# A change to a kernel

A Trainium2 kernel in raw Bass. Each change is traced through the code before it is run; then its result is given, and at the end why.

## The inputs

From the reference program:

~~~python
D_MODEL = 1024
BATCH = 1
SEQ = 256
DEPTH = 1
CHUNK = 64
CONV_WIDTH = 1024
CONV_K = 3
SSM_WIDTH = 512
SSM_GROUP = 16
SSM_GROUPS = SSM_WIDTH // SSM_GROUP
SSM_STATE = 64
DT_MIN = 1e-3
DT_MAX = 1e-1
N_BRANCHES = 2
IN_COLS = 3 * CONV_WIDTH + SSM_WIDTH + N_BRANCHES * D_MODEL
N_EXPERT_GROUPS = 4
EXPERTS_PER_GROUP = 8
N_EXPERTS = N_EXPERT_GROUPS * EXPERTS_PER_GROUP
EXPERT_FF = 512
TOP_K_INNER = 2
EPS = 1e-6
kernel_name = "hybrid_conv_s5_hiermoe_block"
_drawn_inputs = setup_inputs
def setup_inputs(seed: int = 0) -> dict:
    key = jax.random.key(seed)
    ks = jax.random.split(key, 24)
    f32 = jnp.float32
    nrm = lambda k, shape, scale: jax.random.normal(k, shape, f32) * scale
    L_, D = DEPTH, D_MODEL
    G, N, H = SSM_GROUPS, SSM_STATE, SSM_GROUP
    return {
        "x": nrm(ks[0], (BATCH, SEQ, D), 1.0),
        "norm_mix": 1.0 + nrm(ks[1], (L_, D), 0.01),
        "w_in": nrm(ks[2], (L_, D, IN_COLS), D ** -0.5),
        "conv_w": nrm(ks[3], (L_, CONV_K, 1, CONV_WIDTH), CONV_K ** -0.5),
        "conv_b": nrm(ks[4], (L_, CONV_WIDTH), 0.01),
        "w_conv_out": nrm(ks[5], (L_, CONV_WIDTH, D), CONV_WIDTH ** -0.5),
        "ssm_a_re": -0.5 + nrm(ks[6], (L_, G, N), 0.01),
        "ssm_a_im": jnp.pi * jnp.arange(N, dtype=f32)[None, None, :] + nrm(ks[7], (L_, G, N), 0.01),
        "ssm_log_dt": jax.random.uniform(ks[8], (L_, G), f32, math.log(DT_MIN), math.log(DT_MAX)),
        "ssm_b_re": nrm(ks[9], (L_, G, N, H), (2 * H) ** -0.5),
        "ssm_b_im": nrm(ks[10], (L_, G, N, H), (2 * H) ** -0.5),
        "ssm_c_re": nrm(ks[11], (L_, G, H, N), (2 * N) ** -0.5),
        "ssm_c_im": nrm(ks[12], (L_, G, H, N), (2 * N) ** -0.5),
        "ssm_d": nrm(ks[13], (L_, SSM_WIDTH), 1.0),
        "w_glu_a": nrm(ks[14], (L_, SSM_WIDTH, D), SSM_WIDTH ** -0.5),
        "w_glu_b": nrm(ks[15], (L_, SSM_WIDTH, D), SSM_WIDTH ** -0.5),
        "gate_bias": nrm(ks[16], (L_, N_BRANCHES, D), 0.01),
        "w_o": nrm(ks[17], (L_, D, D), D ** -0.5),
        "norm_ffn": 1.0 + nrm(ks[18], (L_, D), 0.01),
        "w_route_group": nrm(ks[19], (L_, D, N_EXPERT_GROUPS), D ** -0.5),
        "b_route_group": nrm(ks[20], (L_, N_EXPERT_GROUPS), 0.01),
        "w_route_expert": nrm(ks[21], (L_, D, N_EXPERTS), D ** -0.5),
        "b_route_expert": nrm(ks[22], (L_, N_EXPERTS), 0.01),
        "w_gate": nrm(jax.random.fold_in(ks[23], 0), (L_, N_EXPERTS, D, EXPERT_FF), D ** -0.5),
        "w_up": nrm(jax.random.fold_in(ks[23], 1), (L_, N_EXPERTS, D, EXPERT_FF), D ** -0.5),
        "w_down": nrm(jax.random.fold_in(ks[23], 2), (L_, N_EXPERTS, EXPERT_FF, D), EXPERT_FF ** -0.5),
        "norm_final": 1.0 + nrm(jax.random.fold_in(ks[23], 3), (D,), 0.01),
    }
def setup_inputs(seed=0):
    import zlib
    import numpy as np
    out = dict(_drawn_inputs(seed))
    spreads = {}
    factors = {'conv_b': 3.541,
     'ssm_a_re': 64.0,
     'ssm_log_dt': 16.452,
     'ssm_b_re': 25.32,
     'ssm_b_im': 17.075,
     'ssm_c_im': 12.059,
     'gate_bias': 8.0,
     'norm_ffn': 2.712,
     'b_route_group': 3.612,
     'b_route_expert': 8.0,
     'norm_final': 34.49,
     'ssm_a_im': 4.196,
     'ssm_c_re': 8.0}
    for name, (base, spread) in spreads.items():
        noise = np.random.default_rng([zlib.crc32(name.encode()), seed]).standard_normal(out[name].shape)
        drawn = base * np.exp(spread * noise) if base else spread * noise
        out[name] = __import__('jax').numpy.asarray(drawn.astype(out[name].dtype))
    for name, factor in factors.items():
        out[name] = (out[name] * factor).astype(out[name].dtype)
    return out
~~~

## The kernel

This version passes the check below. Parts that the changes do not touch are left out, as marked.

~~~python
from contextlib import ExitStack
import concourse.bass as bass
from concourse import mybir
D = 1024
T = 256
P = 128
KD = D // P
TB = T // P
SSM = 512
YB = SSM // P
GROUPS, STATE, GH = 32, 64, 16
ST = GROUPS * STATE // P
NEG, EG, NE = 4, 8, 32
FF = 512
KF = FF // P
EPS = 1e-6
UNIT = 4096
# ... lines 18 to 23 left out
PACK = P // SLOTS
PACKS = NE // PACK
# ... lines 26 to 38 left out
PI_HI, PI_MID = 6.28125, 0.0019350051879882812
PI_LO = TWO_PI - PI_HI - PI_MID
ROUNDER = 12582912.0
# ... lines 42 to 49 stand in the diff
def mixer_schedule():
    mains = []
    for j in range(KD):
# ... lines 53 to 64 left out
    for g, main in enumerate(mains):
# ... lines 66 to 70 left out
def block_kernel(nc, x_in, x_columns, columns, mix, s5_b, s5_c, norm_ffn, route_w, route_b, first, last_rows, last_halves,
# ... lines 72 to 80 left out
    with ctx:
        def sb(name, shape, dt=f32):
            return ctx.enter_context(nc.sbuf_tensor(name, shape, dt))
        def sem(name):
            return ctx.enter_context(nc.semaphore(name))
        ring = sb("ring", [P, RING, UNIT])
        cols = sb("cols", [P, N_COLS])
        ident = sb("ident", [P, P])
# ... lines 89 to 95 left out
        stat = sb("stat", [P, 12])
        halfneg = sb("halfneg", [P, 2])
        minus_one = sb("minus_one", [P, TB])
        wr = sb("wr", [P, KD, NEG + NE])
        br = sb("br", [P, NEG + NE])
# ... lines 101 to 120 left out
        hT = x_region(TB * D, KD, T)
        x_sb = x_region(0, TB, D)
# ... lines 123 to 132 left out
        h2_region = region("h2_region", TB * D)
        zb = h2_region(0, 2, ST, 2 * GH)
        zc = h2_region(D, 2, YB, 2, STATE)
        s_first = h2_region(0, 4, 2, T)
        h2 = h2_region(0, TB, KD, P)
        o_sb = h2_region(0, TB, D)
# ... lines 139 to 141 left out
        mixed = m_region(0, KD, T)
        z_region = region("z_region", KD * T)
        bld = z_region(0, 2, ST, GH)
        btmp = z_region(512, 4, ST, GH)
# ... lines 146 to 151 stand in the diff
        act_sb = z_region(1536, KF, P)
        uT = late_region(KD * T, YB, T)
        g_ffn = late_region(KD * T, D)
        yT = late_region(KD * T + D, YB, T)
        extra3 = late_region(0, UNIT)
        conv_region = region("conv_region", 8 * T + 8)
        xs = conv_region(0, 2, T)
        v_sb = conv_region(2 * T, 2, T + 2)
        ct = conv_region(4 * T + 4, 2, T)
        gate = conv_region(6 * T + 4, 2, T)
# ... lines 162 to 168 stand in the diff
        weight = conv_region(1792, TB, NE)
        rank = conv_region(1856, TB, NE)
        over_no = conv_region(1920, SLOTS)
# ... lines 172 to 181 left out
        bank = [ctx.enter_context(nc.psum_tensor(f"bank{i}", [P, 512], f32)) for i in range(8)]
        loaded = [sem(f"loaded{i}") for i in range(RING)]
        extra_in = [sem(f"extra_in{i}") for i in range(4)]
        units_used = sem("units_used")
# ... lines 186 to 190 left out
        route_in = sem("route_in")
        ffn_in = sem("ffn_in")
# ... lines 193 to 199 left out
        sumsq = sem("sumsq")
        meansq = sem("meansq")
# ... lines 202 to 206 left out
        square_psum = sem("square_psum")
        diag_ready = sem("diag_ready")
        row_psum = sem("row_psum")
# ... lines 210 to 217 stand in the diff
        rho_ready = sem("rho_ready")
        angle_ready = sem("angle_ready")
        sines_ready = sem("sines_ready")
# ... lines 221 to 242 left out
        glu_psum = sem("glu_psum")
        glu_sig = sem("glu_sig")
# ... lines 245 to 256 stand in the diff
        weight_ready = sem("weight_ready")
        expin_ready = sem("expin_ready")
# ... lines 259 to 287 left out
        left_ready = sem("left_ready")
# ... lines 289 to 299 left out
        def mix_slot(u):
            return ring[:, u % MIX_RING, :]
# ... lines 302 to 304 left out
            return max(u for u in range(MIX_UNITS) if u % MIX_RING == slot)
        def mix_loaded(eng, u):
# ... lines 307 to 319 stand in the diff
        def gate_bank(what, n):
            return conv_bank(KD - 2) if what == "gb" and n + GATE_LAG >= KD else ACT_BANK
        def co_bank(n):
            return CO_BANKS[n % len(CO_BANKS)]
        def scaled_half(b, h):
            half = slice(512 * h, 512 * h + 512)
            return (h2[:, b, :, 64 * h:64 * h + 64].rearrange("p k q -> p q k"),
                    x_sb[:, b, half].rearrange("p (q k) -> p q k", k=KD),
                    g_ffn[:, half].rearrange("p (q k) -> p q k", k=KD))
        GATHER_PARTS, GATHER_BANKS = ((0, 1), (2, 3, 4), (5, 6, 7)), (4, 6, 7)
        def gathered(part):
            ks = GATHER_PARTS[part]
            return (xT[:, ks[0]:ks[-1] + 1, :],
                    bank[GATHER_BANKS[part]][:, 0:len(ks) * P].rearrange("p (k s) -> p k s", k=len(ks)))
# ... lines 334 to 338 left out
        def _(sp):
            sp.dma_start(cols[:], columns[:]).then_inc(cols_in, 16)
# ... lines 341 to 343 left out
            for c in range(U_PIECES):
                sp.dma_start(x_raw[:, 2 * c:2 * c + 2, :].rearrange("p k t -> p (k t)"), x_columns[c]).then_inc(x_cols_in[c], 16)
# ... lines 346 to 349 left out
            for u in range(1, MIX_UNITS):
                if u == 1:
                    sp.dma_start(bld.rearrange("p i t h -> p (i t h)"), s5_b[:]).then_inc(b_in, 16)
                    sp.dma_start(cld.rearrange("p i b n -> p (i b n)"), s5_c[:]).then_inc(c_in, 16)
                if u == 5:
                    sp.dma_start(wr.rearrange("p k n -> p (k n)"), route_w[:]).then_inc(route_in, 16)
                    sp.dma_start(br[:], route_b[:]).then_inc(route_in, 16)
                if u >= MIX_RING:
                    sp.wait_ge(units_used, u - MIX_RING + 1)
                sp.dma_start(mix_slot(u), mix[u]).then_inc(loaded[u % MIX_RING], 16)
# ... lines 360 to 362 left out
            def expert_source(pk, what, part):
                if what == "pair":
                    return first[part]
                if what == "rows":
                    return first[8 + part] if pk == 0 else last_rows[part]
# ... lines 368 to 371 left out
            def load_expert_unit(v):
                dst, landed = slots[slot_of(v)]
                src = expert_source(*UNITS[v])
                if v >= len(SLOT_ORDER):
                    sp.wait_ge(expert_units, v - len(SLOT_ORDER) + 1)
                elif slot_of(v) == RING + 2:
                    sp.wait_ge(residual_psum, 1)
# ... lines 379 to 386 stand in the diff
                    sp.wait_ge(units_used, last_mix_unit(slot_of(v)) + 1)
                sp.dma_start(dst[:, 0:src.shape[1]], src).then_inc(landed, 16)
            def over_load():
                with sp.Fori(1, ROUNDS) as rnd:
                    with sp.If(most_r > rnd * SLOTS):
                        with sp.Fori(0, PACKS) as it:
                            base = ((rnd - 1) * PACKS + it + 1) * PACK_UNITS
                            sp.wait_ge(over_units, base)
                            for w in range(PACK_UNITS):
                                e = w % PACK
                                view, landed = ((gate_v, over_gate), (up_v, over_up), (down_v, over_down))[w // PACK]
                                if w == 2 * PACK:
                                    sp.wait_ge(over_units, base + PACK)
                                sp.dma_start(slots[w % (2 * PACK)][0].rearrange("p (e n) -> p e n", e=1),
                                             view[:, bass.ds(it * PACK + e, 1), :]).then_inc(landed, 16)
            sp.wait_ge(s_ready, ST)
            sp.wait_ge(q_used, ST)
# ... lines 404 to 406 left out
            sp.wait_ge(most_ready, 1)
            most_r = sp.value_load(most[0:1, 0:1], min_val=0, max_val=T)
            with sp.If(most_r > SLOTS):
                sp.wait_ge(expert_units, before_last)
                over_load()
                sp.wait_ge(over_done, 1)
            for v in range(before_last, len(UNITS)):
                load_expert_unit(v)
            for b in range(TB):
                sp.wait_ge(out_dve, b + 1)
                sp.wait_ge(out_act, b + 1)
                sp.dma_start(out[0, b * P:(b + 1) * P, :], o_sb[:, b, :]).then_inc(stored, 16)
            sp.wait_ge(stored, 16 * TB)
        @block.gpsimd
        def _(pool):
# ... lines 422 to 434 left out
            nc.gpsimd.tensor_tensor(dt_t[:], eul[:], cols[:, R_LOGDT:R_LOGDT + ST], ALU.pow).then_inc(dt_ready, 1)
# ... lines 436 to 445 left out
            pool.wait_ge(meansq, 1)
            nc.gpsimd.tensor_tensor(stat[:, 4:6], stat[:, 2:4], halfneg[:], ALU.pow).then_inc(rstd, 1)
# ... lines 448 to 453 left out
            def state_sums(t):
                s, sp = state(t), sprod[:, t % 2]
                pool.wait_ge(q_ready, t + 1)
                nc.gpsimd.tensor_tensor(s[:, 0, :], s[:, 0, :], sp[:, 1, :], ALU.subtract)
                nc.gpsimd.tensor_tensor(s[:, 1, :], s[:, 1, :], sp[:, 0, :], ALU.add).then_inc(s_ready, 1)
            for t in range(ST):
                state_sums(t)
            def route_weights():
                pool.wait_ge(exp_ready, 2)
                link(nc.gpsimd.tensor_scalar(rs[:, 10, :], rs[:, 9, :], 1.0, None, ALU.add))
# ... lines 464 to 466 left out
                link(nc.gpsimd.tensor_tensor(rs[:, 14, :], rs[:, 13, :], rs[:, 9, :], ALU.mult))
                pool.wait_ge(member_ready, 1)
# ... lines 469 to 483 stand in the diff
            steps = [0]
            def link(ins):
# ... lines 486 to 489 left out
            for k in range(KD):
                if k % 2 == 0:
                    act.wait_ge(x_cols_in[k // 2], 16)
                nc.scalar.activation(h_raw[:, k, :], x_raw[:, k, :], ACT.Copy,
                                     scale=cols[:, R_GMIX + k:R_GMIX + k + 1]).then_inc(h_raw_ready, 1)
# ... lines 495 to 498 left out
            nc.scalar.activation(rstd_row, bank[0][:, 0:T], ACT.Copy).then_inc(row_ready, 1)
            act.wait_ge(bt_psum, 1)
            for i in range(2):
                ins = nc.scalar.activation(BT[:, :, i, :], bank[4 + i][:].rearrange("p (b n) -> p b n", b=YB), ACT.Copy)
            ins.then_inc(bt_ready, 1)
            def main(what, n):
                if what == "x":
# ... lines 506 to 508 left out
                    nc.scalar.activation(xs[:, n % 2, :], bank[ACT_BANK][:, 0:T], ACT.Copy).then_inc(xs_ready, 1)
                elif what == "ga":
                    act.wait_ge(ga_psum, n + 1)
                    nc.scalar.activation(mixed[:, n, :], bank[gate_bank("ga", n)][:, 0:T], ACT.Sigmoid,
                                         bias=cols[:, R_GATEB + n:R_GATEB + n + 1]).then_inc(ga_ready, 1)
                elif what == "gb":
                    act.wait_ge(gb_psum, n + 1)
                    nc.scalar.activation(gate_b[:, n, :], bank[gate_bank("gb", n)][:, 0:T], ACT.Sigmoid,
                                         bias=cols[:, R_GATEB + KD + n:R_GATEB + KD + n + 1]).then_inc(gb_ready, 1)
# ... lines 518 to 525 left out
            for b in range(TB):
                act.dma_start(x_sb[:, b, :], x_in[0, b * P:(b + 1) * P, :]).then_inc(x_in_s[b], 16)
            act.dma_start(g_ffn, norm_ffn.to_broadcast([P, D])).then_inc(ffn_in, 16)
            for n in range(KD):
                act.wait_ge(glu_psum, 2 * n + 1)
# ... lines 531 to 547 stand in the diff
                if n == 0:
                    ins = nc.scalar.activation(rt[:, :, 1, 0:NEG], rt[:, :, 0, 0:NEG], ACT.Exp)
                else:
                    ins = nc.scalar.activation(rs[:, 9, :], rs[:, 8, :], ACT.Exp)
                ins.then_inc(exp_ready, 1)
            def expert_pack(o, done, gate_used):
                for part in range(2):
                    if part == 1:
                        act.wait_ge(wselT_psum[o], done)
                        nc.scalar.activation(wselT, bank[5][:, 0:TB * P].rearrange("p (b t) -> p b t", b=TB),
                                             ACT.Copy).then_inc(wselT_ready[o], 1)
                    act.wait_ge(gather_psum[o], done * 3 - 2 + part)
                    nc.scalar.activation(*gathered(part), ACT.Copy).then_inc(xT_act[o], 1)
# ... lines 561 to 563 left out
                nc.scalar.activation(actT, bank[4][:].rearrange("p (c s) -> p c s", c=KF),
                                     ACT.Copy).then_inc(actT_ready[o], 1)
                act.wait_ge(down_psum[o], done * 2 - 1)
                nc.scalar.activation(y_sb[:, 0:512], bank[6][:], ACT.Copy).then_inc(y_act[o], 1)
# ... lines 568 to 575 left out
            for pk in range(PACKS - 1):
                expert_pack(0, pk + 1, gate_used(pk))
                if pk == 0:
                    act.dma_start(g_fin[0:1, :], norm_final.unsqueeze(0)).then_inc(fin_in, 16)
                if pk == 1:
                    for h in range(2):
                        act.wait_ge(fin_psum, h + 1)
                        nc.scalar.activation(g_fin[:, 512 * h:512 * h + 512], bank[4 + h][:], ACT.Copy).then_inc(fin_ready, 1)
# ... lines 584 to 590 left out
            def square(b, h):
                i = 2 * b + h
                nc.scalar.activation(junk[:, i], bank[i][:], ACT.Square, accum_out=stat[:, 6 + i:7 + i]).then_inc(sumsq, 1)
# ... lines 594 to 602 left out
            for b in range(TB):
                act.wait_ge(rstd, 3 + b)
                nc.scalar.activation(o_sb[:, b, 0:512], o_sb[:, b, 0:512], ACT.Copy, scale=stat[:, 4 + b:5 + b]).then_inc(out_act, 1)
        @block.vector
        def _(dve):
            steps = [0]
            def link(ins):
                steps[0] += 1
# ... lines 611 to 618 stand in the diff
                V.tensor_scalar(stat[:, 2 + b:3 + b], stat[:, 7 + 2 * b:8 + 2 * b], 1.0 / D, stat[:, b:b + 1],
                                ALU.mult, ALU.add).then_inc(meansq, 1)
            for piece in range(U_PIECES):
# ... lines 622 to 624 left out
                if piece >= 1:
                    dve.wait_ge(square_step, 2 * piece)
                    V.tensor_tensor(square_sum, squares[:, 0] if piece == 1 else square_sum, squares[:, piece], ALU.add)\
# ... lines 628 to 630 left out
            are, aim = cols[:, R_ARE:R_ARE + ST], cols[:, R_AIM:R_AIM + ST]
# ... lines 632 to 635 left out
            link(V.tensor_scalar(c(7), c(3), 1.0 / TWO_PI, ROUNDER, ALU.mult, ALU.add))
# ... lines 637 to 641 left out
            V.tensor_scalar(stat[:, 2:4], bank[1][:, 0:TB], 1.0 / D, EPS, ALU.mult, ALU.add).then_inc(meansq, 1)
# ... lines 643 to 676 left out
            for piece in range(U_PIECES):
                V.tensor_tensor(hT[:, 2 * piece:2 * piece + 2, :], h_raw[:, 2 * piece:2 * piece + 2, :],
                                rstd_row.unsqueeze(1).to_broadcast([P, 2, T]), ALU.mult).then_inc(hT_ready, 2)
# ... lines 680 to 739 left out
            def rotations(b):
# ... lines 741 to 749 left out
                V.tensor_tensor(o[1], o[1], tmp, ALU.add).then_inc(rot_ready, 1)
# ... lines 751 to 782 left out
            def y_pre(b):
                dve.wait_ge(q_used, 4 * b + 4)
                V.scalar_tensor_tensor(yT[:, b, :], uT[:, b, :], cols[:, R_SSMD + b:R_SSMD + b + 1],
                                       bank[Y_BANK][:, 0:T], ALU.mult, ALU.add).then_inc(ypre_ready, 1)
            def main(what, n):
                if what == "c" and n > 0:
                    conv(n)
                elif what == "co":
                    dve.wait_ge(ya_psum, n + 1)
                    dve.wait_ge(ga_ready, n + 1)
                    V.tensor_tensor(mixed[:, n, :], bank[co_bank(n)][:, 0:T], mixed[:, n, :], ALU.mult).then_inc(ya_ready, 1)
            for what, n in SCHEDULE:
                if what == "step":
                    s5_step(n)
                elif what == "ypre":
# ... lines 798 to 802 left out
            for n in range(KD):
                dve.wait_ge(glu_sig, n + 1)
                dve.wait_ge(glu_psum, 2 * n + 2)
                link(V.tensor_tensor(xs[:, 0, :], bank[2 * (n % 2) + 1][:, 0:T], gate[:, n % 2, :], ALU.mult))
# ... lines 807 to 826 stand in the diff
                return rt[:, :, i, 0:n]
            def first_of(values, best, n, tmp):
                for b in range(TB):
                    ins = V.scalar_tensor_tensor(tmp[:, b], values[:, b], rs[:, best, b:b + 1], from_end[:, NE - n:], ALU.is_equal, ALU.mult)
                link(ins)
                link(V.tensor_reduce(rs[:, 15, :], tmp, AX.X, ALU.max))
# ... lines 833 to 847 stand in the diff
            first_of(lg[:, :, 0:NEG], 0, NEG, rcol(5, NEG))
            for b in range(TB):
                ins = V.tensor_scalar(rt[:, b, 4, 0:NEG], rt[:, b, 5, 0:NEG], rs[:, 15, b:b + 1], MASKED, ALU.not_equal, ALU.mult)
            link(ins)
            for b in range(TB):
                ins = V.tensor_tensor(rt[:, b, 6, :].rearrange("p (g e) -> p g e", g=NEG),
                                      lg[:, b, NEG:].rearrange("p (g e) -> p g e", g=NEG),
                                      rt[:, b, 4, 0:NEG].unsqueeze(2).to_broadcast([P, NEG, EG]), ALU.add)
# ... lines 856 to 858 left out
            link(V.scalar_tensor_tensor(rcol(6), rcol(7), 3.0 * MASKED, rcol(6), ALU.mult, ALU.add))
# ... lines 860 to 862 left out
            V.tensor_tensor(member[:], rcol(7), rcol(8), ALU.add).then_inc(member_ready, 1)
            dve.wait_ge(exp_ready, 1)
            V.tensor_reduce(rs[:, 11, :], rcol(1, NEG), AX.X, ALU.add).then_inc(group_sum, 1)
# ... lines 866 to 868 left out
            V.tensor_tensor(rank, rcol(11), bank[5][:, 0:2 * NE].rearrange("p (b n) -> p b n", b=TB), ALU.add).then_inc(rank_ready, 1)
# ... lines 870 to 872 left out
            def expert_pack(o, done, number, rank_of, weight_of, weighted=None):
                shape = [P, TB, PACK, SLOTS]
                V.tensor_tensor(sel, number.unsqueeze(1).unsqueeze(1).to_broadcast(shape),
                                rank_of.unsqueeze(3).to_broadcast(shape), ALU.is_equal).then_inc(sel_ready[o], 1)
# ... lines 877 to 880 left out
                V.tensor_tensor(wsel, sel, weight_of.unsqueeze(3).to_broadcast(shape), ALU.mult).then_inc(wsel_ready[o], 1)
# ... lines 882 to 889 left out
                V.tensor_copy(y_sb[:, 512:D], bank[7][:]).then_inc(y_dve[o], 1)
# ... lines 891 to 897 left out
            def over_experts():
                V.tensor_scalar(over_no, slot_no[:], float(SLOTS), None, ALU.add).then_inc(over_slots, 1)
                with dve.Fori(1, ROUNDS) as rnd:
                    with dve.If(most_r > rnd * SLOTS):
# ... lines 902 to 905 left out
                        V.tensor_scalar(over_no, over_no, float(SLOTS), None, ALU.add).then_inc(over_slots, 1)
# ... lines 907 to 914 left out
            def times_gain(b, h):
                half = slice(512 * h, 512 * h + 512)
                V.tensor_tensor(o_sb[:, b, half], bank[2 * b + h][:], g_fin[:, half], ALU.mult).then_inc(fg_ready, 1)
            def scaled_right(b):
                V.scalar_tensor_tensor(o_sb[:, b, 512:D], bank[2 * b + 1][:], stat[:, 4 + b:5 + b], g_fin[:, 512:D],
                                       ALU.mult, ALU.mult).then_inc(out_dve, 1)
            for b in range(TB):
# ... lines 922 to 932 stand in the diff
                scaled_right(b)
        @block.tensor
        def _(pe):
            pe.sem_inc(over_units, PACK_UNITS)
            MM = nc.tensor.matmul
            def keep_clock(to, n):
                for _ in range(n):
                    MM(bank[to][:, 0:P], ident[:], ident[:], start=True, stop=True)
            pe.wait_ge(consts, 1)
            keep_clock(1, 7)
            owed = [0]
            def project(dst, w, n, rhs, done, kn=KD, arrives=None):
                for k in range(kn):
                    if arrives is not None:
                        pe.wait_ge(arrives, k + 1)
                    ins = MM(dst, w[:, k, n * P:(n + 1) * P], rhs[:, k, :], start=k == 0, stop=k == kn - 1)
                    if k == 0 and owed[0]:
                        ins.then_inc(units_used, owed[0])
# ... lines 951 to 1036 left out
            def scan_in(b):
# ... lines 1038 to 1043 left out
                for i in range(2):
                    for q in range(4):
                        ins = MM(bank[4 + q][:, i * T:(i + 1) * T], BT[row_tile(q), b, i, :], uT[row_tile(q), b, :],
                                 start=True, stop=True)
                ins.then_inc(bu_psum, 4)
            def scan_out(b):
# ... lines 1050 to 1052 left out
                for i in range(2):
                    for q in range(4):
                        ins = MM(bank[Y_BANK][row_tile(q), 0:T], CT[:, i, b, row_tile(q)], state(4 * b + q)[:, i, :],
                                 start=i == 0, stop=i == 1)
                ins.then_inc(q_used, 4)
            for what, n in SCHEDULE:
                if what == "bu":
                    scan_in(n)
                elif what == "out":
                    scan_out(n)
                elif what not in ("step", "ypre", "gelu"):
# ... lines 1064 to 1081 stand in the diff
                    pe.wait_ge(ya_ready, 7 + n)
                if n >= 2:
                    pe.wait_ge(mixed_ready, n - 1)
                mix_loaded(pe, U_GLU[n // 4])
                for i in range(2):
# ... lines 1087 to 1127 stand in the diff
            MM(bank[5][:, NE:2 * NE], upper16[:], member[:, 1, :], start=False, stop=True)
            MM(bank[5][:, 2 * NE:3 * NE], ones16[:], member[:, 0, :], start=True, stop=False)
            MM(bank[5][:, 2 * NE:3 * NE], ones16[:], member[:, 1, :], start=False, stop=True).then_inc(rank_psum, 1)
            keep_clock(7, 7)
# ... lines 1132 to 1138 left out
            def quarter(e):
                return slice(SLOTS * e, SLOTS * e + SLOTS)
            def gather(o, ks):
                for k in ks:
                    part = GATHER_PARTS.index(next(p for p in GATHER_PARTS if k in p))
# ... lines 1144 to 1245 left out
            def last_down():
                first = units_before(PACKS - 1, ("gate", "up"))
# ... lines 1248 to 1261 left out
            def main_loaded(pk):
                def of(i):
                    first = units_before(pk) + PACK * i
# ... lines 1265 to 1275 left out
            def spread_gain():
                pe.wait_ge(fin_in, 16)
                for h in range(2):
                    MM(bank[4 + h][:], ones[0:1, :], g_fin[0:1, 512 * h:512 * h + 512], start=True, stop=True).then_inc(fin_psum, 1)
# ... lines 1280 to 1293 left out
def in_tiles(w, tiles, columns):
    return w.reshape(tiles, P, columns).transpose(1, 0, 2).reshape(P, tiles * columns)
def laid_out(inputs):
    import numpy as np
    one = {name: np.asarray(a)[0] if name not in ("norm_final",) else np.asarray(a) for name, a in inputs.items()}
    def column(vector):
        return vector.reshape(-1, P).T
# ... lines 1301 to 1321 stand in the diff
        return w.reshape(PACK, P, parts_of, -1).transpose(2, 1, 0, 3)
    gate, up = pack_of("w_gate", 0, 4), pack_of("w_up", 0, 4)
    pairs = np.stack([gate, up], axis=1).reshape(8, P, UNIT)
    first = np.concatenate([pairs, pack_of("w_down", 0, KF).reshape(KF, P, UNIT)])
    last = pack_of("w_down", PACKS - 1, KF)
# ... lines 1327 to 1333 stand in the diff
def kernel(**inputs):
    import numpy as np
# ... lines 1336 to 1339 left out
    for name, laid in laid_out(inputs).items():
        a = np.ascontiguousarray(laid)
        arrays[f"in_{name}"] = a
        args.append(nc.dram_tensor(f"in_{name}", a.shape, mybir.dt.from_np(a.dtype), kind="ExternalInput").ap())
    args.append(nc.dram_tensor("out_dram", (1, T, D), mybir.dt.float32, kind="ExternalOutput").ap())
# ... lines 1345 to 1347 left out
~~~

## The check

Each version is built for the chip and then run in the instruction-level simulator with its race detector on. The run must end, and the outputs must be finite and agree with the reference within bounds. A version can fail by a data race, a semaphore race, a deadlock, NaN or inf, wrong values, a read of memory that it has not written, or a refusal by the build. The simulator fills memory that was never written with NaN and refuses most reads of bytes that still belong to an earlier tile.

## Change 1, to the kernel above

~~~diff
--- before.py
+++ after.py
@@ -42,8 +42,8 @@
 PI_CLAMP = 3.1415925
 EULER = 2.718281828459045
 MASKED = -1.0e30
-R_GMIX, R_ARE, R_AIM, R_LOGDT, R_CONVW, R_CONVB, R_GATEB, R_SSMD, N_COLS = 0, 8, 24, 40, 56, 80, 88, 104, 108
-EVEN_BANKS, ODD_BANKS = (0, 1, 4, 5), (2, 3, 6, 7)
+R_GMIX, R_ARE, R_AIM, R_LOGDT, R_CONVW, R_CONVB, R_GATEB, R_SSMD, R_GFFN, N_COLS = \
+    0, 8, 24, 40, 56, 80, 88, 104, 108, 116
 N_LOGITS = NEG + NE
 STATES_KEPT = 6
 GATE_LAG = 2
@@ -146,6 +146,7 @@
         cld = z_region(1536, 2, YB, STATE)
         z_sb = z_region(0, KD, T)
         xT = z_region(0, KD, P)
+        x2_junk = z_region(0, 4, 512)
         y_sb = z_region(0, D)
         silu = z_region(1024, FF)
         actT = z_region(1024, KF, P)
@@ -162,7 +163,6 @@
         rt = conv_region(0, TB, 12, NE)
         lg = rt[:, :, 2:4, :].rearrange("p b i n -> p b (i n)")[:, :, 0:N_LOGITS]
         g_fin = conv_region(0, D)
-        lgT = conv_region(1024, T)[0:N_LOGITS, :]
         sel = conv_region(1024, TB, PACK, SLOTS)
         wsel = conv_region(1280, TB, PACK, SLOTS)
         wselT = conv_region(1536, TB, P)
@@ -210,8 +210,6 @@
         row_ready = sem("row_ready")
         hT_ready = sem("hT_ready")
         dt_ready = sem("dt_ready")
-        hT_act = sem("hT_act")
-        hT_dve = sem("hT_dve")
         u_psum = sem("u_psum")
         u_ready = sem("u_ready")
         expo_ready = sem("expo_ready")
@@ -245,12 +243,12 @@
         mixed_ready = sem("mixed_ready")
         wo_psum = sem("wo_psum")
         x2_ready = sem("x2_ready")
-        xg_dve = sem("xg_dve")
         xg_pool = sem("xg_pool")
         h2_ready = sem("h2_ready")
-        h2T_psum = sem("h2T_psum")
-        lgT_psum = sem("lgT_psum")
-        lgT_ready = sem("lgT_ready")
+        wr_ready = sem("wr_ready")
+        x2T_psum = sem("x2T_psum")
+        x2T_act = sem("x2T_act")
+        x2T_dve = sem("x2T_dve")
         logits_psum = sem("logits_psum")
         residual_psum = sem("residual_psum")
         group_sum = sem("group_sum")
@@ -307,13 +305,17 @@
             eng.wait_ge(loaded[u % MIX_RING], 16 * transfers_to(u % MIX_RING, range(u + 1)))
         def w8(u):
             return mix_slot(u).rearrange("p (k n) -> p k n", k=KD)
-        def w4(u):
-            return mix_slot(u).rearrange("p (k n) -> p k n", k=4)
         U_U, U_PARTS, U_CO, U_GLU, U_WO = 0, {"x": 1, "b": 2, "c": 3, "ga": 4, "gb": 5}, 11, (13, 14), (15, 16)
         def glu_half(u):
             return mix_slot(u).rearrange("p (i k n) -> p i k n", i=2, k=4)
-        def psum_half(i):
-            return bank[i // 2][:, (i % 2) * T:(i % 2) * T + T]
+        QUARTERS = [(h, b) for h in range(2) for b in range(TB)]
+        def half_of(h):
+            return slice(512 * h, 512 * h + 512)
+        def turned_bank(h, b, c):
+            return 0 if (h, b) == (1, 1) and c >= 2 else 2 * b + h
+        def turned_tokens(h, b, c0, c1):
+            return (hT[:, 4 * h + c0:4 * h + c1, b * P:(b + 1) * P],
+                    bank[turned_bank(h, b, c0)][:, c0 * P:c1 * P].rearrange("p (k t) -> p k t", t=P))
         ACT_BANK, Y_BANK, CO_BANKS = 0, 3, (0, 2, 1)
         def conv_bank(j):
             return 1 + j % 2
@@ -379,8 +381,7 @@
                     sp.wait_ge(h2_ready, TB)
                 elif slot_of(v) == RING + 3:
                     sp.wait_ge(units_used, MIX_UNITS)
-                    sp.wait_ge(xg_pool, TB)
-                    sp.wait_ge(xg_dve, TB)
+                    sp.wait_ge(xg_pool, 2 * TB)
                 elif slot_of(v) == MIX_RING:
                     sp.wait_ge(mixed_ready, KD)
                 elif slot_of(v) < RING:
@@ -469,15 +470,22 @@
                 nc.gpsimd.tensor_tensor(rt[:, :, 9, :], rt[:, :, 7, :], rs[:, 13, :].unsqueeze(2).to_broadcast([P, TB, NE]), ALU.mult)
                 link(nc.gpsimd.tensor_tensor(rt[:, :, 10, :], rt[:, :, 8, :], rs[:, 14, :].unsqueeze(2).to_broadcast([P, TB, NE]), ALU.mult))
                 nc.gpsimd.tensor_tensor(weight, rt[:, :, 9, :], rt[:, :, 10, :], ALU.add).then_inc(weight_ready, 1)
+            pool.wait_ge(route_in, 32)
+            nc.gpsimd.tensor_tensor(wr[:], wr[:], cols[:, R_GFFN:R_GFFN + KD].unsqueeze(2).to_broadcast([P, KD, N_LOGITS]),
+                                    ALU.mult).then_inc(wr_ready, 1)
+            def times_gain(i):
+                h, b = QUARTERS[i]
+                pool.wait_ge(x2_ready, i + 1)
+                nc.gpsimd.tensor_tensor(*scaled_half(b, h), ALU.mult).then_inc(xg_pool, 1)
             pool.wait_ge(ffn_in, 16)
-            for b in range(TB):
-                pool.wait_ge(x2_ready, 2 * b + 1)
-                nc.gpsimd.tensor_tensor(*scaled_half(b, 0), ALU.mult).then_inc(xg_pool, 1)
-            pool.wait_ge(meansq, 2)
+            for i in range(3):
+                times_gain(i)
+            pool.wait_ge(meansq, 1 + TB)
             nc.gpsimd.tensor_tensor(stat[:, 4:6], stat[:, 2:4], halfneg[:], ALU.pow).then_inc(rstd, 1)
+            times_gain(3)
             route_weights()
             for b in range(TB):
-                pool.wait_ge(meansq, 3 + b)
+                pool.wait_ge(meansq, 2 + TB + b)
                 nc.gpsimd.tensor_tensor(stat[:, 4 + b:5 + b], stat[:, 2 + b:3 + b], halfneg[:, 0:1], ALU.pow).then_inc(rstd, 1)
         @block.scalar
         def _(act):
@@ -531,17 +539,15 @@
                 if n >= 2:
                     act.wait_ge(mixed_ready, n - 1)
                 nc.scalar.activation(gate[:, n % 2, :], bank[2 * (n % 2)][:, 0:T], ACT.Sigmoid).then_inc(glu_sig, 1)
-            for b in range(TB):
-                act.wait_ge(x2_ready, 2 * (b + 1))
-                if b:
-                    act.wait_ge(sumsq, b)
-                nc.scalar.activation(y_sb, x_sb[:, b, :], ACT.Square, accum_out=stat[:, b:b + 1]).then_inc(sumsq, 1)
-            for k in EVEN_BANKS:
-                act.wait_ge(h2T_psum, k - k % 2 + 2)
-                nc.scalar.activation(hT[:, k, :], psum_half(8 + k), ACT.Copy).then_inc(hT_act, 1)
-            act.wait_ge(h2T_psum, KD)
+            for i, (h, b) in enumerate(QUARTERS):
+                act.wait_ge(x2_ready, i + 1)
+                nc.scalar.activation(x2_junk[:, i], x_sb[:, b, half_of(h)], ACT.Square,
+                                     accum_out=stat[:, 6 + 2 * b + h:7 + 2 * b + h]).then_inc(sumsq, 1)
+                act.wait_ge(x2T_psum, i + 1)
+                nc.scalar.activation(*turned_tokens(h, b, 0 if i < 3 else 2, 4), ACT.Copy).then_inc(x2T_act, 1)
             act.wait_ge(rstd, 2)
             for b in range(TB):
+                act.wait_ge(xg_pool, 3 + b)
                 nc.scalar.activation(h2[:, b], h2[:, b], ACT.Copy, scale=stat[:, 4 + b:5 + b]).then_inc(h2_ready, 1)
             for n in range(2):
                 act.wait_ge(expin_ready, n + 1)
@@ -611,8 +617,6 @@
                 ins.then_inc(dve_step, 1)
                 dve.wait_ge(dve_step, steps[0])
             V = nc.vector
-            def mean_square():
-                V.tensor_scalar(stat[:, 2:4], stat[:, 0:2], 1.0 / D, EPS, ALU.mult, ALU.add).then_inc(meansq, 1)
             def left_mean(b):
                 V.tensor_scalar(stat[:, b:b + 1], stat[:, 6 + 2 * b:7 + 2 * b], 1.0 / D, EPS, ALU.mult, ALU.add).then_inc(left_ready, 1)
             def row_mean(b):
@@ -807,20 +811,22 @@
                 link(V.tensor_tensor(xs[:, 1, :], xs[:, 0, :], gate_b[:, n, :], ALU.mult))
                 V.tensor_tensor(mixed[:, n, :], mixed[:, n, :], xs[:, 1, :], ALU.add).then_inc(mixed_ready, 1)
                 dve.wait_ge(mixed_ready, n + 1)
-            dve.wait_ge(ffn_in, 16)
             for b in range(TB):
                 dve.wait_ge(x_in_s[b], 16)
-                for h in range(2):
-                    xs_h = x_sb[:, b, 512 * h:512 * h + 512]
-                    dve.wait_ge(wo_psum, 2 * b + h + 1)
-                    V.tensor_tensor(xs_h, bank[4 + 2 * b + h][:], xs_h, ALU.add).then_inc(x2_ready, 1)
-                dve.wait_ge(x2_ready, 2 * b + 2)
-                V.tensor_tensor(*scaled_half(b, 1), ALU.mult).then_inc(xg_dve, 1)
-            dve.wait_ge(sumsq, 2)
-            mean_square()
-            for k in ODD_BANKS:
-                dve.wait_ge(h2T_psum, k - k % 2 + 2)
-                V.tensor_copy(hT[:, k, :], psum_half(8 + k)).then_inc(hT_dve, 1)
+            for i, (h, b) in enumerate(QUARTERS):
+                dve.wait_ge(wo_psum, i + 1)
+                V.tensor_tensor(x_sb[:, b, half_of(h)], bank[4 + 2 * b + h][:], x_sb[:, b, half_of(h)], ALU.add).then_inc(x2_ready, 1)
+                if h == 0:
+                    dve.wait_ge(sumsq, i + 1)
+                    left_mean(b)
+                    dve.wait_ge(left_ready, i + 1)
+                elif b == 0:
+                    dve.wait_ge(sumsq, i + 1)
+                    row_mean(b)
+            dve.wait_ge(x2T_psum, 2 * TB)
+            V.tensor_copy(*turned_tokens(1, 1, 0, 2)).then_inc(x2T_dve, 1)
+            dve.wait_ge(sumsq, 2 * TB)
+            row_mean(1)
             def per_token(ap, n):
                 return ap.unsqueeze(2).to_broadcast([P, TB, n])
             def rcol(i, n=NE):
@@ -833,15 +839,12 @@
             def first_match(hot, values, best, n, tmp):
                 first_of(values, best, n, tmp)
                 link(V.tensor_tensor(hot, tmp, per_token(rs[:, 15, :], n), ALU.is_equal))
-            dve.wait_ge(lgT_psum, 1)
-            V.tensor_copy(lgT, bank[4][0:N_LOGITS, 0:T]).then_inc(lgT_ready, 1)
-            dve.wait_ge(logits_psum, 1)
             dve.wait_ge(route_in, 32)
-            logits = bank[4][:, T:T + TB * N_LOGITS].rearrange("p (b n) -> p b n", b=TB)
             dve.wait_ge(rstd, 2)
             for b in range(TB):
                 r = stat[:, 4 + b:5 + b]
-                ins = V.scalar_tensor_tensor(lg[:, b, :], logits[:, b, :], r, br[:], ALU.mult, ALU.add)
+                dve.wait_ge(logits_psum, b + 1)
+                ins = V.scalar_tensor_tensor(lg[:, b, :], bank[4 + 2 * b][:, 0:N_LOGITS], r, br[:], ALU.mult, ALU.add)
             link(ins)
             link(V.tensor_reduce(rs[:, 0, :], lg[:, :, 0:NEG], AX.X, ALU.max))
             V.tensor_tensor(rcol(0, NEG), lg[:, :, 0:NEG], per_token(rs[:, 0, :], NEG), ALU.subtract).then_inc(expin_ready, 1)
@@ -922,11 +925,11 @@
                 dve.wait_ge(moe_psum, b + 1)
                 times_gain(b, 0)
             for b in range(TB):
-                dve.wait_ge(sumsq, 2 + 1 + b)
+                dve.wait_ge(sumsq, 2 * TB + 1 + b)
                 left_mean(b)
-            dve.wait_ge(left_ready, TB)
-            for b in range(TB):
-                dve.wait_ge(sumsq, 2 + 3 + b)
+            dve.wait_ge(left_ready, 2 * TB)
+            for b in range(TB):
+                dve.wait_ge(sumsq, 2 * TB + 3 + b)
                 row_mean(b)
             for b in range(TB):
                 dve.wait_ge(rstd, 3 + b)
@@ -1064,18 +1067,35 @@
                     main(what, n)
                 if (what, n) == ("c", 0):
                     state_matrices()
-            def project_out(k):
-                pe.wait_ge(mixed_ready, k + 1)
-                mix_loaded(pe, U_WO[k // 4])
-                for b in range(TB):
-                    for h in range(2):
-                        ins = MM(bank[4 + 2 * b + h][:], mixed[:, k, b * P:(b + 1) * P],
-                                 w4(U_WO[k // 4])[:, k % 4, 512 * h:512 * h + 512], start=k == 0, stop=k == KD - 1)
-                        if owed[0]:
-                            ins.then_inc(units_used, owed[0])
-                            owed[0] = 0
-                        if k == KD - 1:
-                            ins.then_inc(wo_psum, 1)
+            def project_out(h, b, ks):
+                mix_loaded(pe, U_WO[h])
+                for k in ks:
+                    if (h, b) == (0, 0):
+                        pe.wait_ge(mixed_ready, k + 1)
+                    ins = MM(bank[4 + 2 * b + h][:], mixed[:, k, b * P:(b + 1) * P], w8(U_WO[h])[:, k, :],
+                             start=k == 0, stop=k == KD - 1)
+                    if owed[0]:
+                        ins.then_inc(units_used, owed[0])
+                        owed[0] = 0
+                    if k == KD - 1:
+                        ins.then_inc(wo_psum, 1)
+            def turn_tokens(h, b):
+                pe.wait_ge(x2_ready, 2 * h + b + 1)
+                for c in range(4):
+                    ins = nc.tensor.transpose(bank[turned_bank(h, b, c)][:, c * P:(c + 1) * P],
+                                              x_sb[:, b, 512 * h + c * P:512 * h + (c + 1) * P], ident[:])
+                ins.then_inc(x2T_psum, 1)
+            def route_product(h, b):
+                for c in range(4):
+                    if (h, b) == (1, 1) and c == 0:
+                        pe.wait_ge(x2T_dve, 1)
+                    elif c == 0 or ((h, b) == (1, 1) and c == 2):
+                        pe.wait_ge(x2T_act, 2 * h + b + 1)
+                    k = 4 * h + c
+                    ins = MM(bank[4 + 2 * b][:, 0:N_LOGITS], hT[:, k, b * P:(b + 1) * P], wr[:, k, :],
+                             start=k == 0, stop=k == KD - 1)
+                if h == 1:
+                    ins.then_inc(logits_psum, 1)
             pe.wait_ge(y_ready, YB)
             for n in range(KD):
                 if n < 2:
@@ -1087,41 +1107,32 @@
                     project(bank[2 * (n % 2) + i][:, 0:T], glu_half(U_GLU[n // 4])[:, i], n % 4, yT, glu_psum, YB)
                 if n % 4 == 3:
                     owed[0] += 1
-            for k in range(KD):
-                project_out(k)
-                if k == 3:
-                    owed[0] += 1
+            project_out(0, 0, range(KD))
+            project_out(0, 1, range(4))
+            turn_tokens(0, 0)
+            project_out(0, 1, range(4, KD))
+            owed[0] += 1
+            pe.wait_ge(wr_ready, 1)
+            project_out(1, 0, range(3))
+            route_product(0, 0)
+            turn_tokens(0, 1)
+            project_out(1, 0, range(3, KD))
+            project_out(1, 1, range(3))
+            route_product(0, 1)
+            turn_tokens(1, 0)
+            project_out(1, 1, range(3, 7))
+            route_product(1, 0)
+            project_out(1, 1, range(7, KD))
             pe.wait_ge(wo_psum, 2 * TB)
             pe.sem_inc(units_used, 1)
-            for b in range(TB):
-                keep_clock(0, (2, 5)[b])
-                pe.wait_ge(xg_pool, b + 1)
-                pe.wait_ge(xg_dve, b + 1)
-                for k in range(KD):
-                    if b == 0 and k % 2 == 0:
-                        pe.wait_ge(x2_ready, k // 2 + 1)
-                    ins = nc.tensor.transpose(psum_half(8 + k)[:, b * P:(b + 1) * P], h2[:, b, k, :], ident[:])
-                    if b == TB - 1:
-                        ins.then_inc(h2T_psum, 1)
-            pe.wait_ge(route_in, 32)
-            for k in range(KD):
-                if k in EVEN_BANKS:
-                    pe.wait_ge(hT_act, max(2, EVEN_BANKS.index(k) + 1))
-                else:
-                    pe.wait_ge(hT_dve, ODD_BANKS.index(k) + 1)
-                ins = MM(bank[4][0:N_LOGITS, 0:T], wr[:, k, :], hT[:, k, :], start=k == 0, stop=k == KD - 1)
-            ins.then_inc(lgT_psum, 1)
+            keep_clock(5, 4)
+            turn_tokens(1, 1)
+            route_product(1, 1)
             for b in range(TB):
                 for h in range(2):
-                    ins = MM(bank[2 * b + h][:], ident[:], x_sb[:, b, 512 * h:512 * h + 512], start=True, stop=True)
-                    if (b, h) == (0, 0):
-                        pe.wait_ge(lgT_ready, 1)
-                        for c in range(TB):
-                            ins = nc.tensor.transpose(bank[4][:, T + c * N_LOGITS:T + (c + 1) * N_LOGITS],
-                                                      lgT[:, c * P:(c + 1) * P], ident[0:N_LOGITS, 0:N_LOGITS])
-                        ins.then_inc(logits_psum, 1)
+                    ins = MM(bank[2 * b + h][:], ident[:], x_sb[:, b, half_of(h)], start=True, stop=True)
             ins.then_inc(residual_psum, 1)
-            keep_clock(7, 14)
+            keep_clock(7, 9)
             pe.wait_ge(member_ready, 1)
             MM(bank[5][:, 0:NE], upper16[:], member[:, 0, :], start=True, stop=True)
             MM(bank[5][:, NE:2 * NE], ones16[:], member[:, 0, :], start=True, stop=False)
@@ -1301,21 +1312,21 @@
     log_dt = np.repeat(one["ssm_log_dt"].reshape(ST, 2).T, STATE, axis=0)
     columns = np.concatenate([column(one["norm_mix"]), column(one["ssm_a_re"]), column(one["ssm_a_im"]), log_dt,
                               column(one["conv_w"]), column(one["conv_b"]), column(one["gate_bias"]),
-                              column(one["ssm_d"])], axis=1)
+                              column(one["ssm_d"]), column(one["norm_ffn"])], axis=1)
     def in_part(c0):
         return in_tiles(one["w_in"][:, c0:c0 + 512], KD, 512)
     def conv_out(h):
         return in_tiles(one["w_conv_out"][:, 512 * h:512 * h + 512], KD, 512)
     def glu(h):
         return np.concatenate([in_tiles(one[w][:, 512 * h:512 * h + 512], YB, 512) for w in ("w_glu_b", "w_glu_a")], axis=1)
-    def out_rows(h):
-        return in_tiles(one["w_o"][512 * h:512 * h + 512], 4, D)
+    def out_columns(h):
+        return in_tiles(one["w_o"][:, 512 * h:512 * h + 512], KD, 512)
     parts = [0, D, 2 * D, 3 * D + SSM, 3 * D + SSM + D]
     mix = np.stack([in_part(3 * D)] + [in_part(c0 + 512 * half) for half in range(2) for c0 in parts]
-                   + [conv_out(0), conv_out(1), glu(0), glu(1), out_rows(0), out_rows(1)])
+                   + [conv_out(0), conv_out(1), glu(0), glu(1), out_columns(0), out_columns(1)])
     s5_b = np.stack([one[b].reshape(ST, P, GH).transpose(1, 0, 2) for b in ("ssm_b_re", "ssm_b_im")], axis=1)
     s5_c = np.stack([one[c].reshape(YB, P, STATE).transpose(1, 0, 2) for c in ("ssm_c_re", "ssm_c_im")], axis=1)
-    route_w = np.concatenate([one["w_route_group"], one["w_route_expert"]], axis=1).reshape(P, KD * N_LOGITS)
+    route_w = np.concatenate([one["w_route_group"], one["w_route_expert"]], axis=1)
     route_b = np.tile(np.concatenate([one["b_route_group"], one["b_route_expert"]]), (P, 1))
     def pack_of(name, pk, parts_of):
         w = one[name][pk * PACK:(pk + 1) * PACK]
@@ -1327,7 +1338,7 @@
     halves = last[KF - 1].reshape(P, PACK, 2, 512).transpose(2, 0, 1, 3)
     x_columns = one["x"].reshape(T, U_PIECES, 2, P).transpose(1, 3, 2, 0).reshape(U_PIECES, P, 2 * T)
     return {"x": inputs["x"], "x_columns": x_columns, "columns": columns, "mix": mix, "s5_b": s5_b.reshape(P, -1), "s5_c": s5_c.reshape(P, -1),
-            "norm_ffn": inputs["norm_ffn"], "route_w": route_w, "route_b": route_b, "first": first,
+            "norm_ffn": inputs["norm_ffn"], "route_w": in_tiles(route_w, KD, N_LOGITS), "route_b": route_b, "first": first,
             "last_rows": last[:KF - 1].reshape(KF - 1, P, UNIT), "last_halves": halves.reshape(2, P, UNIT // 2),
             "w_gate": inputs["w_gate"], "w_up": inputs["w_up"], "w_down": inputs["w_down"],
             "norm_final": inputs["norm_final"]}
~~~

### Trace

1. The hunks, in order.
- Constants: `R_GFFN` = 108, `N_COLS` 108 to 116.
- New `x2_junk = z_region(0, 4, 512)`; `lgT` removed.
- Semaphores: `hT_act`, `hT_dve`, `xg_dve`, `h2T_psum`, `lgT_*` go; `wr_ready`, `x2T_psum`, `x2T_act`, `x2T_dve` come.
- Helpers: `QUARTERS` = (0,0), (0,1), (1,0), (1,1) as (h,b); `turned_bank`, `turned_tokens`.
- SP: slot `RING + 3` waits `xg_pool` 4.
- Pool: scales `wr` in place; four `times_gain`; `meansq` waits 3, then 4 and 5.
- ACT: four squares into `stat[:, 6+2b+h]`; copies from banks 0 to 3 into `hT`.
- DVE: `mean_square` replaced by `left_mean`/`row_mean`; logits read from banks 4 and 6; final counts shifted.
- PE: `project_out(h, b, ks)`, `turn_tokens`, `route_product`, `keep_clock(5, 4)`.
- Host: `w_o` by column halves, `route_w` by `in_tiles`, `norm_ffn` column added.

2. Layouts. `w8(U_WO[h])[:, k, :]` is [128, 512] with rows k*128+p of column half h, matching `out_columns`. `hT[:, 4h+c, tokens]` holds feature (4h+c)*128+p; `wr[p, k]` is row k*128+p; `column(norm_ffn)` gives `cols[p, 108+k]` = gain of the same feature. `lg` multiplies by `r` afterwards. The three agree. Pool's operands `wr`, `cols` are SBUF fp32.

3. Counts. `sumsq`: 4 here, then final squares 5 to 8; DVE waits 5, 6, 7, 8. `left_ready`: 1, 2, then 4. `meansq`: 1 at the start, `row_mean(0)` 2, `row_mean(1)` 3, final 4, 5; Pool waits 3, 4, 5. `row_mean(b)` reads `stat[:, 7+2b]`: column 7 is i=2 (wait `sumsq` 3), column 9 is i=3 (wait 4). `units_used`: one owed after `project_out(0, 1, range(4, KD))`, one `sem_inc`, two as before. The first fires on the first matmul of `project_out(1, 0)`; matmuls complete in program order (the Trainium skill, "TensorE: Matmul & The Clock Gate"), so unit 15's readers are done.

4. Cycle? `turn_tokens(0,0)` needs `x2_ready` 1, from `wo_psum` 1, already issued. DVE at i=0 needs `sumsq` 1, which needs `x2_ready` 1 only. ACT's i=1 square sits behind `x2T_psum` 1, issued. `route_product(0,1)` needs `x2T_act` 2 from `turn_tokens(0,1)`, earlier on PE. `turn_tokens(1,1)` needs `x2_ready` 4; DVE passes i=2 once `sumsq` 3 comes, behind `x2T_psum` 2. `xg_pool` 4 follows `meansq` 3, which needs no later ACT line. Every wait has an earlier producer.

5. Banks 4 to 7. First writes by `project_out`: the GLU loop waits `ya_ready` and `y_ready`, as for the old projection. `route_product(0,0)` writes bank 4 with `start=True` after `x2T_act` 1, behind `x2_ready` 1, DVE's read of bank 4. Bank 6 likewise through `x2T_act` 2. Between k=3 and k=4 does a start flag clear bank 4 or 6? The starts in between go to banks 5, 7, 2, 1, 3, 0, so the bits survive. `keep_clock(5, 4)`: PE passed `x2_ready` 3 in `turn_tokens(1,0)`, so DVE's bank 5 read is finished. `keep_clock(7, 9)` follows `x2_ready` 4. DVE reads bank 4 after `logits_psum` 1, bank 6 after 2.

6. Banks 0 to 3. `turned_bank` gives 0, 2, 1, then 3 (c<2) and 0 (c≥2). GLU readers: PE waited `mixed_ready` 8, which follows DVE's reads of banks 1, 3 and, through `glu_sig` 8, ACT's reads of 0, 2. The second write of bank 0 (columns 256 to 511) follows `x2T_act` 1. For (1,1) ACT reads bank 0, `turned_tokens(1,1,2,4)` columns 256:512, and DVE bank 3 columns 0:256: different banks, both after `x2T_psum` 4. The residual matmuls come after `route_product(1,1)`, which waited `x2T_dve` 1 and `x2T_act` 4.

7. `hT` against `x_sb`. Both are carved from `x_region`: `x_sb` at 0 to 2048, `hT` from 2048, disjoint. Old readers of `hT` are PE matmuls before the transposes. The removed `h2T_psum` wait guarded PE's reads of `h2`, which are gone; `xg_pool` 3+b covers halves (0,b), (1,b): counts 1 and 3 for b=0, 2 and 4 for b=1.

8. `x2_junk` covers z_region 0 to 2048, all of `z_sb`; the old target `y_sb` covered 0 to 1024. Is a reader of `z_sb` still running? Its readers are left out; the conv-out results feed `ya_ready` 8, waited on by PE before `wo_psum` 1. Slices `[:, i]` are disjoint, so ACT has no write-after-write. The later `xT` writes come after `gather_psum`, behind DVE's `sumsq` 4 wait through routing.

9. `stat` columns. At i=0, `left_mean(0)` writes column 0; earlier use of columns 0 to 5 ended long before. Does `row_mean(1)` see column 1? `dve.wait_ge(left_ready, 2)` at i=1 closes it. Pool's `pow` writes 4:6 after `meansq` 3. In the final stage `left_mean(b)` rewrites column b, last read by `row_mean(b)`; DVE has since waited `rstd` 2, which follows `meansq` 3. Final `row_mean` rewrites 2:4, read by Pool's `pow`, closed by the same wait. Final squares rewrite 6 to 9, read by DVE before `meansq` 3; ACT waited `rstd` 2. `row_mean(0)`'s increment to 2 has no waiter at 2; both increments come from DVE's FIFO queue.

10. Pool's new `wr` instruction and neighbours. It stands after the `state_sums` loop and waits `route_in` 32, both DMAs, issued at u == 5. `cols` was already read by Pool at `dt_t`; its `cols_in` wait is left out. PE reads `wr` after `wr_ready` 1. Next, `times_gain(0)` writes `h2`, aliasing `s_first`, `zb`, `zc`; `x2_ready` 1 follows `y_ready` 4. Pool now writes both halves: q ranges 0:64 and 64:128 of each k, disjoint. `times_gain` reads `x_sb` alongside ACT and PE, all reads. `route_weights` touches `rs`, `rt`, not `h2`.

11. Removed waits. DVE's `ffn_in` goes with its `g_ffn` read. SP's `xg_pool` 4 covers all `g_ffn` reads before `extra3` is overwritten. Of the other `late_region` readers, `yT` by GLU matmuls is covered by `units_used`; `late_region(0, ...)` content is left out, but the last `units_used` increment follows `wo_psum` 4. PE's `route_in` wait is carried by `wr_ready`. The rank matmuls into bank 5 follow `member_ready`, after both logit reads. The old `lgT` waits go with `lgT`.

12. One more look at `mixed`: only (0,0) waits `mixed_ready`, up to 8, and runs first. Any reuse of `m_region` by SP is left out; slot `MIX_RING` waits `mixed_ready` 8 unchanged, and `mixed` was read by PE after that point before too only up to `units_used`, not decidable from the printed lines.

13. Weighing. No certain fault is found; counts, layouts and banks agree. The riskiest new access is the second transpose write into bank 0 in `turn_tokens(1,1)`, closed by `pe.wait_ge(x2T_act, 2 * h + b + 1)` in `route_product(0,0)`, with the residual overwrite closed by `x2T_act` 4 and `x2T_dve` 1. A race on an aliased region with unseen readers is the remaining possibility. The version should pass.

Verdict before the run: it passes the check (chance of passing: 77 in 100).

### Result

The version passed the check. It also gave the right result on a Trainium2 chip.

## Why change 1 passed

A near version failed with a data race:

~~~text
PsumBankConflict: PSUM bank conflict (core 0): Activation READ(bank3) and the earlier DVE READ(bank3) both use PSUM bank 3, partitions 0-31, and nothing orders them: the earlier instruction is DVE instruction #362 and engine Activation is only synchronized with DVE instructions through #361.
Prior Instruction I-1510 : DVE TensorCopy wait:S[x2T_psum]>=4 out=[dt.float32@x_region_set+3200:[[4096, 128], [256, 2], [1, 128]]] in=[dt.float32@bank3_set:[[512, 128], [1, 256]]]  update:S[x2T_dve]++1
[cut]
~~~

From that version to this one:

~~~diff
--- before.py
+++ after.py
@@ -312,7 +312,9 @@
         def half_of(h):
             return slice(512 * h, 512 * h + 512)
+        def turned_bank(h, b, c):
+            return 0 if (h, b) == (1, 1) and c >= 2 else 2 * b + h
         def turned_tokens(h, b, c0, c1):
             return (hT[:, 4 * h + c0:4 * h + c1, b * P:(b + 1) * P],
-                    bank[2 * b + h][:, c0 * P:c1 * P].rearrange("p (k t) -> p k t", t=P))
+                    bank[turned_bank(h, b, c0)][:, c0 * P:c1 * P].rearrange("p (k t) -> p k t", t=P))
         ACT_BANK, Y_BANK, CO_BANKS = 0, 3, (0, 2, 1)
         def conv_bank(j):
@@ -1081,5 +1083,5 @@
                 pe.wait_ge(x2_ready, 2 * h + b + 1)
                 for c in range(4):
-                    ins = nc.tensor.transpose(bank[2 * b + h][:, c * P:(c + 1) * P],
+                    ins = nc.tensor.transpose(bank[turned_bank(h, b, c)][:, c * P:(c + 1) * P],
                                               x_sb[:, b, 512 * h + c * P:512 * h + (c + 1) * P], ident[:])
                 ins.then_inc(x2T_psum, 1)
~~~

The tightest place is the last quarter, (h, b) = (1, 1). Two engines evacuate it at once: ACT copies `turned_tokens(h, b, 0 if i < 3 else 2, 4)` and DVE copies `turned_tokens(1, 1, 0, 2)`. Both wait only for `x2T_psum` 4, and nothing orders one against the other.

The deciding rule is in the Trainium skill, "PSUM — Partial Sum Buffer": two engines on one bank and quadrant collide, even two reads of disjoint columns, with an error status and wrong data. The message agrees.

The line that keeps it right is `return 0 if (h, b) == (1, 1) and c >= 2 else 2 * b + h`. DVE reads bank 3, columns 0:256; ACT reads bank 0, columns 256:512. Bank 0 is free by then: `route_product(0, 0)` waited `x2T_act` 1, ACT's copy out of it. The residual matmuls follow `x2T_dve` 1 and `x2T_act` 4.

The near version used `bank[2 * b + h]` in `turned_tokens` and `turn_tokens`, so all four transposes went to bank 3. The message names I-1510, DVE's `TensorCopy` waiting on `x2T_psum` 4 and reading 256 columns of `bank3`. The Activation read of bank 3 is likely ACT's i = 3 copy; its instruction is cut. The near version on a chip: not run.

The trace in hindsight. The forecast was right. Step 6 decided it: for (1,1) ACT reads bank 0 and DVE bank 3, "different banks, both after `x2T_psum` 4". Step 1 is false in one detail: ACT copies from banks 0, 2, 1 and again 0, never from bank 3, which only DVE's `turned_tokens(1, 1, 0, 2)` reads; step 6 has it right. Step 5's list of starts leaves out bank 6, which `route_product(0, 1)` opens between the two halves of bank 4's group, without harm to bank 4. Step 13 ranked the second write into bank 0 as riskiest; the near version shows the sharper risk was the ACT and DVE read pair. Step 8 (readers of `z_sb`), step 10 (the `cols_in` wait, the aliases of `h2`), step 11 (`late_region(0, ...)`) and step 12 (reuse of `m_region`) rested on left-out lines. The race detector's pass settles those doubts for the check, and the chip run gave the right result.

To carry over. When one PSUM evacuation is split between ACT and DVE behind the same semaphore, compute the bank and quadrant each one reads: disjoint columns of one bank and quadrant still collide, so they need different banks or quadrants, or an order between them. If part of the output moves to another bank, find the wait that frees that bank first.
